# A change to a kernel

A Trainium2 kernel in Tile. Each change is traced through the code before it is run; then its result is given, and at the end why.

## The inputs

From the reference program:

~~~python
D_MODEL = 1024
BATCH = 1
SEQ = 1024
DEPTH = 1
DEC_BATCH = 8
DEC_SEQ = 8
PAST_LEN = 8192
PAGE_SIZE = 128
N_META = 16
D_CONV = D_MODEL
D_POOL = D_MODEL
CONV_WIDTH = 31
POOL_WINDOWS = (2, 4, 8, 16)
N_POOL_GROUPS = len(POOL_WINDOWS)
POOL_GROUP = D_POOL // N_POOL_GROUPS
POOL_MAX = max(POOL_WINDOWS)
CONV_BUF = CONV_WIDTH - 1
POOL_BUF = POOL_MAX - 1
RMS_EPS = 1e-6
LN_EPS = 1e-5
SPLITS = (D_CONV, D_CONV, D_CONV, D_POOL, D_POOL, D_MODEL, D_MODEL)
D_IN = sum(SPLITS)
kernel_name = "gated_conformer_conv_multiscale_pool_decoder_step"
_drawn_inputs = setup_inputs
def setup_inputs(seed: int = 0) -> dict:
    key = jax.random.key(seed)
    ks = jax.random.split(key, 20)
    f32 = jnp.float32
    nrm = lambda k, s, sc: jax.random.normal(k, s, f32) * sc
    return {
        'x_prompt': nrm(ks[0], (BATCH, SEQ, D_MODEL), 1.0),
        'x_sample': nrm(ks[1], (DEC_BATCH, DEC_SEQ, D_MODEL), 1.0),
        'state_conv': nrm(ks[2], (DEPTH, DEC_BATCH, CONV_BUF, D_CONV), 0.5),
        'state_pool': nrm(ks[3], (DEPTH, DEC_BATCH, POOL_BUF, D_POOL), 1.0),
        'meta_tokens': nrm(ks[4], (N_META, D_MODEL), 1.0),
        'norm_g': 1.0 + nrm(ks[5], (DEPTH, D_MODEL), 0.1),
        'w_in': nrm(ks[6], (DEPTH, D_MODEL, D_IN), D_MODEL ** -0.5),
        'conv_w': nrm(ks[7], (DEPTH, CONV_WIDTH, D_CONV), CONV_WIDTH ** -0.5),
        'conv_b': nrm(ks[8], (DEPTH, D_CONV), 0.01),
        'ln_g': 1.0 + nrm(ks[9], (DEPTH, D_CONV), 0.1),
        'ln_b': nrm(ks[10], (DEPTH, D_CONV), 0.01),
        'w_conv_out': nrm(ks[11], (DEPTH, D_CONV, D_MODEL), D_CONV ** -0.5),
        'w_pool_mix': nrm(ks[12], (DEPTH, N_POOL_GROUPS, POOL_GROUP, POOL_GROUP), POOL_GROUP ** -0.5),
        'pool_scale': 1.0 + nrm(ks[13], (DEPTH, D_POOL), 0.1),
        'w_pool_out': nrm(ks[14], (DEPTH, D_POOL, D_MODEL), D_POOL ** -0.5),
        'w_out': nrm(ks[15], (DEPTH, D_MODEL, D_MODEL), D_MODEL ** -0.5),
        'final_g': 1.0 + nrm(ks[16], (D_MODEL,), 0.1),
    }
def setup_inputs(seed=0):
    import zlib
    import numpy as np
    out = dict(_drawn_inputs(seed))
    spreads = {}
    factors = {'conv_b': 8.0, 'ln_b': 30.904}
    for name, (base, spread) in spreads.items():
        noise = np.random.default_rng([zlib.crc32(name.encode()), seed]).standard_normal(out[name].shape)
        drawn = base * np.exp(spread * noise) if base else spread * noise
        out[name] = __import__('jax').numpy.asarray(drawn.astype(out[name].dtype))
    for name, factor in factors.items():
        out[name] = (out[name] * factor).astype(out[name].dtype)
    return out
~~~

## The kernel

This version passes the check below. Parts that the changes do not touch are left out, as marked.

~~~python
from collections import deque
from contextlib import ExitStack
import concourse.bass as bass
import concourse.tile as tile
from concourse import mybir
from concourse._compat import with_exitstack
F32 = mybir.dt.float32
F32R = mybir.dt.float32r
AF = mybir.ActivationFunctionType
ALU = mybir.AluOpType
AX = mybir.AxisListType
P = 128
D = 1024
NK = D // P
NQ = NK // 2
META = 16
SEQ = 1024
TP = META + SEQ
DB, DS = 8, 8
TS = DB * DS
TALL = TP + TS
N1 = TALL // 3
T2 = TALL - META
CW = 31
CB = CW - 1
PB = 15
HM, HP, HS = META // 2, SEQ // 2, TS // 2
HT = HM + HP + HS
H2 = HP + HS
UNITS1 = ((0, HT // 2), (HT // 2, HT))
UNITS2 = ((HM, HM + H2 // 2), (HM + H2 // 2, HT))
UNITS3 = ((0, H2 // 2), (H2 // 2, H2))
ES = CB + DS
PS = PB + DS
# ... lines 35 to 44 stand in the diff
ON_DVE = ("q4",)
def t_op(n):
    return 0.22 + n / 960
VG, GG, SG, PG, PSG, GAG, GBG = (8 * i for i in range(7))
OFF_NG, OFF_CB, OFF_LG, OFF_LB, OFF_PS, OFF_CW = 0, 8, 16, 24, 32, 40
NPAR = 40 + NK * CW
@with_exitstack
def hybrid_trunk_kernel(
    ctx: ExitStack,
    tc: tile.TileContext,
    xT: bass.AP,
    xres: bass.AP,
    sconv: bass.AP,
    spool: bass.AP,
# ... lines 59 to 61 left out
    w_in: bass.AP,
    w_co: bass.AP,
    w_mix: bass.AP,
# ... lines 65 to 70 left out
    o_cs: bass.AP,
    o_ps: bass.AP,
):
    nc = tc.nc
    act, dve, pe, pool, sp = nc.scalar, nc.vector, nc.tensor, nc.gpsimd, nc.sync
    const = ctx.enter_context(tc.tile_pool(name="const", bufs=1))
    wp = ctx.enter_context(tc.tile_pool(name="wp", bufs=1))
    sl = ctx.enter_context(tc.tile_pool(name="sl", bufs=NSLOT))
    sm = ctx.enter_context(tc.tile_pool(name="sm", bufs=2))
    dram = ctx.enter_context(tc.tile_pool(name="dram", bufs=1, space=bass.MemoryType.DRAM))
    ps2 = ctx.enter_context(tc.tile_pool(name="ps2", bufs=4, space=bass.MemoryType.PSUM))
    def slot(name, shape=(T2,), dt=F32):
        return sl.tile([P, *shape], dt, tag="slot", name=name, bufs=NSLOT)
    def bank2(name):
        return ps2.tile([P, 2, 512], F32, tag="bank2", name=name, bufs=4)
    ctx.enter_context(tc.manual_schedule(engines={e.engine for e in (act, dve, pe, pool, sp)}))
    pv = const.tile([P, NPAR], F32, name="pv")
    ones32 = const.tile([P, P], F32, name="ones32")
    ones = const.tile([P, P], F32R, name="ones")
    pool.memset(ones32, 1.0 / D)
    pool.tensor_copy(ones, ones32)
    def col(off, i):
        return pv[:, off + i : off + i + 1]
    def split(dst_h, dst_l, src):
        act.copy(dst_h, src)
        dve.tensor_tensor(dst_l, src, dst_h.bitcast(F32), ALU.subtract)
    def split_dma(dst_h, dst_l, src):
        act.copy(dst_h, src)
        act.mul(dst_l, dst_h.bitcast(F32), -1.0)
        pool.dma_start(out=dst_l, in_=src, accum_op=ALU.add)
    def half_raw(name):
        return wp.tile([P, NQ, P], F32, tag="ws", name=name, bufs=NWS)
    def op_tile(name, shape):
        return wp.tile([P, *shape], F32R, tag="wop", name=name, bufs=NOP)
    def half(name, n=HT, dt=F32):
        return wp.tile([P, n], dt, tag="z", name=name, bufs=NZ, padded_shape=[P, HT])
    def half2(name, n):
        return half(name, n).rearrange("p (a b) -> p a b", a=2)
    def v3(ap, n):
        return ap.rearrange("p (a b) -> p a b", b=n)
    def gemm(out, w, xs, units, ks, first, last):
        for k in ks:
            for i, (a, b) in enumerate(((0, 0), (0, 1), (1, 0))):
                for u, (lo, hi) in enumerate(units):
                    pe.matmul(
                        out[:, u, : hi - lo],
                        w(k, a),
                        xs(k, b)[:, lo:hi],
                        start=first and k == ks[0] and i == 0,
                        stop=last and k == ks[-1] and i == 2,
                        skip_group_check=True,
                    )
    due = []
    clock = {"pe": 0.0, "dve": 0.0, "step": 0}
    def defer(steps, run):
        due.append((clock["step"] + steps, run))
    def step(us):
        clock["step"] += 1
        clock["pe"] += us
        for x in [x for x in due if x[0] <= clock["step"]]:
            due.remove(x)
            x[1]()
    def refine(r, a, t):
        dve.tensor_tensor(t, r, r, ALU.mult)
# ... lines 135 to 142 stand in the diff
            for u in range(2):
                c = slice(u * n // 2, (u + 1) * n // 2)
                for i in range(2):
                    pe.matmul(ps[:, u, : n // 2], ones, hl[i][:, half, c], start=(i == 0), stop=(i == 1))
            act.copy(v3(out[:, half], n // 2), ps[:, :, : n // 2])
        return out
    def inv_root(a, n, eps, name):
        r, t = slot(f"ir_{name}", (2, n)), slot(f"it_{name}", (2, n))
        dve.tensor_scalar(t, a, eps, None, ALU.add)
        act.activation(r, t, AF.Ln)
        act.activation(r, r, AF.Exp, scale=-0.5)
        act.activation(t, r, AF.Square)
        dve.scalar_tensor_tensor(t, a, eps, t, ALU.add, ALU.mult)
        dve.tensor_scalar(t, t, -0.5, 1.5, ALU.mult, ALU.add)
        dve.tensor_tensor(r, r, t, ALU.mult)
        return r
    xs = [slot(f"x{k}", (2, HT)) for k in range(NK)]
    xg = [[slot(f"xg{h}{k}", (2, HT), F32R) for k in range(NK)] for h in range(2)]
    def scale_x(k, h, c):
        src = xs[k][:, h, c]
        hi, lo = xg[h][k][:, 0, c], xg[h][k][:, 1, c]
        act.mul(hi, src, col(OFF_NG, k))
        dve.scalar_tensor_tensor(lo, src, col(OFF_NG, k), hi.bitcast(F32), ALU.mult, ALU.subtract)
    warm = bank2("warm")
    for _ in range(WARM):
        pe.matmul(warm[:, 0, :P], ones32, ones32, start=True, stop=True)
    NF = 4
    d_raw = dram.tile([NK, P, 2, HT], F32, name="d_raw")
    w_raw = [[half_raw(f"raw_p{i}{b}") for b in range(2)] for i in range(NX)]
    ws = []
    for i in range(NX):
        ws.append([op_tile(f"w{s}_p{i}", (NK, P)) if i < 3 else slot(f"w{s}_p{i}", (NK, P), F32R) for s in "hl"])
# ... lines 175 to 180 left out
        sp.dma_start(out=raw_part(i, lo, hi), in_=w_in[PG + i][:, lo:hi])
# ... lines 182 to 184 left out
        sp.dma_start(out=xs[k][:, h, c], in_=xT[k, :, h * HT + c.start : h * HT + c.stop])
    for lo, hi in cuts:
# ... lines 187 to 196 left out
        for lo in (0, NQ):
# ... lines 198 to 200 left out
    def keep_raw(j, h, ps):
        z = half(f"rawp{j}{h}")
        act.copy(v3(z, HT // 2), ps[:, :, : HT // 2])
        act.dma_start(out=d_raw[j][:, h], in_=z)
# ... lines 205 to 215 left out
    outs = [bank2(f"pp{i}0") for i in range(NF)]
    for lo, hi in cuts:
# ... lines 218 to 228 left out
    for i in range(NF, NX):
        for lo in (0, NQ):
            split_first(i, lo, lo + NQ)
    for k in range(NK):
        scale_x(k, 1, full)
    def squares(ks):
        for k in ks:
            if k == 0:
                act.activation(xsum, xs[0], AF.Square)
            else:
                sq = slot(f"xsq{k}", (2, HT))
                act.activation(sq, xs[k], AF.Square)
                dve.tensor_tensor(xsum, xsum, sq, ALU.add)
    squares((0, 1))
    for i in range(NF):
        keep_raw(i, 0, outs[i])
    for i in range(NF, NX):
        ps = bank2(f"pp{i}0")
        plain(ps, ws[i], 0, every)
        outs.append(ps)
    squares((2, 3, 4, 5, 6, 7))
    for i in range(NF, NX):
        keep_raw(i, 0, outs[i])
    def plain1(i):
        outs[i] = bank2(f"pp{i}1")
        plain(outs[i], ws[i], 1, every)
    plain1(0)
    xtot = totals(xsum, HT, "x")
    rms = inv_root(xtot, HT, RMS_EPS, "x")
    keep_raw(0, 1, outs[0])
    hx = [[], []]
    def split_x(h, ks, how):
        for k in ks:
# ... lines 262 to 283 stand in the diff
    def push(group, soon=False):
        todo.insert(1 if soon and todo else len(todo), deque(group))
    def fill(until=None):
        while todo and (until is None or clock["dve"] < until):
            if not todo[0]:
                todo.popleft()
                continue
            cost, run = todo[0].popleft()
            clock["dve"] += cost
            run()
    class Block:
        def __init__(self, src, name):
            self.name, self.src = name, src
        def load(self):
            self.raw = [half_raw(f"raw{b}_{self.name}") for b in range(2)]
            for b in range(2):
                sp.dma_start(out=self.raw[b], in_=self.src[:, b * NQ : (b + 1) * NQ])
        def split(self, how=split_dma):
            self.op = []
            for b in range(2):
                o = op_tile(f"w{b}_{self.name}", (2, NQ, P))
                how(o[:, 0], o[:, 1], self.raw[b])
                self.op.append(o)
        def __call__(self, k, s):
            return self.op[k // NQ][:, s, k % NQ]
    class Weights:
        def __init__(self, src, name):
            self.name = name
            a, b, c, d = (x[:, i * NQ : (i + 1) * NQ] for x in src for i in range(2))
            self.src = {"a": ("a", a), "q3": ("c", c), "q2": ("d", d), "b": ("b", b)}
            self.raw, self.op = {}, {}
        def load(self, what):
            if what in self.src:
                key, src = self.src[what]
                self.raw[key] = half_raw(f"{key}_{self.name}")
                sp.dma_start(out=self.raw[key], in_=src)
        def sum(self, what):
# ... lines 321 to 325 left out
        def split(self, what):
            o = op_tile(f"wo{what}_{self.name}", (2, NQ, P))
            if what in ON_DVE:
                split(o[:, 0], o[:, 1], self.raw[what])
                spend(512)
            else:
                split_dma(o[:, 0], o[:, 1], self.raw[what])
            self.op[what] = o
    queue = []
    def prepare(t):
        for lead, f in (
            (LEAD_LOAD, Weights.load),
            (LEAD_SUM, Weights.sum),
            (LEAD_SPLIT, Weights.split),
# ... lines 340 to 343 left out
    def product(out, w, t, units, first, last):
        prepare(clock["t"])
        gemm(out, lambda k, s: w[:, s, k], lambda k, s: t[k][:, s], units, tuple(range(NQ)), first, last)
        clock["t"] += 1
        step(T_PRODUCT)
    def seven(w, units, put):
        n = units[0][1] - units[0][0]
        name = w.name
        def product_of(out, what, t, first, last):
            product(out, w.op.pop(what), t_ops[t], units, first, last)
        def keep(what):
            z = half2(f"{what}_{name}", 2 * n)
            act.copy(z, x[:, :, :n])
            return z
# ... lines 358 to 369 stand in the diff
        fill(clock["pe"])
        product_of(y, "b", "21", False, True)
        put(0, 0, y[:, :, :n])
        fill(clock["pe"])
        product_of(x, "q1", "T1", False, False)
        c4 = keep("c4")
        fill(clock["pe"])
        yield
        fill(clock["pe"] - t_op(2 * n))
        dve.scalar_tensor_tensor(c4, v[:, :, :n], -1.0, c4, ALU.mult, ALU.subtract)
        spend(2 * n)
        product_of(x, "q4", "22", False, True)
        put(0, 1, x[:, :, :n])
        yield
        fill(clock["pe"])
        product_of(v, "d", "T4", False, True)
        put(1, 1, c4)
        yield
        dve.scalar_tensor_tensor(c2, v[:, :, :n], -1.0, c2, ALU.mult, ALU.subtract)
# ... lines 389 to 398 stand in the diff
    def parts4(z):
        return z[:, :HM], z[:, HM : HM + HP], v3(z[:, HM + HP :], DS)
    lraw = {}
    def pool_load(j):
        if j < NK:
# ... lines 404 to 409 stand in the diff
        def start():
# ... lines 411 to 417 stand in the diff
                    e[:, META + h * HP : META + (h + 1) * HP],
                    es[:, h * DB // 2 : (h + 1) * DB // 2, PB:],
                )
                for o, r, f in zip(dst, parts4(lraw[j][h]), parts4(rms[:, h])):
                    if j < NX:
# ... lines 423 to 430 stand in the diff
            cur[2] = slot(f"pw{j}_{d}", (TP,))
            cur[3] = st.tile([P, DB, PS], F32, tag="pws", name=f"pws{j}_{d}")
            dve.tensor_tensor(cur[2][:, lo:], s[:, lo:], s[:, lo - d : TP - d], ALU.add)
# ... lines 434 to 475 stand in the diff
            Conv.more()
        @staticmethod
        def more():
            for x in chunks:
                if len(Conv.fetched) < 2 and not hasattr(x, "e"):
                    Conv.fetched.append(x)
                    x.fetch()
# ... lines 483 to 495 stand in the diff
            s = v3(self.e[:, META + k : TP + k], HP)
            if k == 0:
                self.c = slot(f"c{i}", (2, H2))
            c = self.c[:, :, :HP]
            if k == 0:
                dve.tensor_scalar(c, s, wk, col(OFF_CB, i), ALU.mult, ALU.add)
            else:
                dve.scalar_tensor_tensor(c, s, wk, c, ALU.mult, ALU.add)
        def sample(self, b):
            i = self.i
            wk = pv[:, OFF_CW + i * CW : OFF_CW + (i + 1) * CW].unsqueeze(1).to_broadcast([P, DS, CW])
            tap = half(f"tap{i}{b}", 2 * DS * CW).rearrange("p (b t k) -> p b t k", b=2, t=DS)
            for b2 in range(2):
                src = self.es[:, b + b2, : DS + CW - 1]
                win = bass.AP(src.tensor, src.offset, [src.ap[0], [1, DS], [1, CW]])
                dve.tensor_tensor(tap[:, b2], win, wk, ALU.mult)
            cs = self.c[:, :, HP:]
            o = cs[:, b // 4, b % 4 * DS : (b % 4 + 2) * DS]
            dve.tensor_reduce(o, tap.rearrange("p b t k -> p (b t) k"), AX.X, ALU.add)
            if b == DB - 2:
                dve.tensor_scalar(cs, cs, col(OFF_CB, i), None, ALU.add)
# ... lines 517 to 531 stand in the diff
            z = half(f"zp{i}{h}")
            act.copy(v3(z, HT // 2), ps)
            act.dma_start(out=d_raw[i][:, h], in_=z)
        elif kind == "g":
# ... lines 536 to 556 stand in the diff
        s3, s1, s2, s4 = (half(f"ts{i}{k}") for i in (3, 1, 2, 4))
        dve.tensor_tensor(s3, xb[:, 1], xa[:, 1], ALU.subtract)
        dve.tensor_tensor(s1, xa[:, 0], xa[:, 1], ALU.subtract)
        dve.scalar_tensor_tensor(s2, s1, -1.0, xb[:, 1], ALU.mult, ALU.subtract)
        dve.scalar_tensor_tensor(s4, s2, -1.0, xb[:, 0], ALU.mult, ALU.subtract)
        spend(HT, 4)
        for name, src in (("T3", s3), ("T2", s2), ("T1", s1), ("T4", s4)):
            t = slot(f"t{name}{k}", (2, HT), F32R)
# ... lines 565 to 571 stand in the diff
    }
    pairs = []
    for name in ORDER.split():
        for r1, r2, name, units, put in steps[name[0]](int(name[1])):
            w = Weights((r1, r2), name)
            pairs.append((w, seven(w, units, put)))
    queue.append((pairs[0][0], "a"))
    for n, (w, _) in enumerate(pairs):
        queue += [(w, x) for x in ("q3", "q2", "b", "q1")]
        if n + 1 < len(pairs):
            queue.append((pairs[n + 1][0], "a"))
        queue += [(w, x) for x in ("q4", "d")]
    def of_half(t):
        return v3(t, H2 // 2)
    def fetch_half(src, h, name):
        t = half(f"{name}{h}", H2)
        sp.dma_start(out=t, in_=src[:, h])
        return t
    def gemm_half(name, w, xs, h, nk):
        ps = bank2(f"{name}{h}")
        gemm(ps, w, lambda k, s: xs[k][h][:, s], UNITS3, tuple(range(nk)), True, True)
        return ps[:, :, : H2 // 2]
    def operand(name, src, how):
# ... lines 595 to 615 stand in the diff
    for n, (kind, i) in enumerate(blocks):
        left = len(blocks) - n
# ... lines 618 to 624 stand in the diff
            for t in range(-LEAD_LOAD, -LEAD_SPLIT):
                prepare(t)
        for h in (0, 1) if left > 1 else (1, 0):
            ps = bank2(f"p{kind}{i}{h}")
# ... lines 629 to 636 stand in the diff
                if h:
                    make_t(2, split)
                    make_t(3, split)
            if left > 1:
                fill(clock["pe"])
        if kind == "p":
            push(pool_work(i), soon=False)
# ... lines 644 to 744 stand in the diff
    def load_merge(d):
        ltb[d] = [fetch_half(d_tb[d], h, f"ltb{d}") for h in range(2)]
        lga[d] = [fetch_half(d_sga[d], h, f"lga{d}") for h in range(2)]
    def load_wo(k, tiles):
        wo[k] = []
        for n in range(2):
            raw = half_raw(f"rawo{k}{n}").rearrange("p a b -> p (a b)")
            sp.dma_start(out=raw, in_=w_out[k][:, n * 512 : (n + 1) * 512])
            t = tiles(n)
            split(t[0], t[1], raw)
            wo[k].append(t)
    def wo_op(k):
        def tiles(n):
            o = op_tile(f"wo{k}{n}", (2, 512))
            return o[:, 0], o[:, 1]
        return tiles
    def wo_slot(k):
        def tiles(n):
            o = slot(f"wo{k}{n}", (2, 512), F32R)
            return o[:, 0], o[:, 1]
        return tiles
    def wo_ws(k):
        def tiles(n):
            return [
                wp.tile([P, 512], F32R, tag="ws", name=f"wo{k}{n}{s}", bufs=NWS) for s in "hl"
            ]
        return tiles
    load_merge(0)
    for d in range(NK):
        if d + 1 < NK:
            load_merge(d + 1)
# ... lines 776 to 782 stand in the diff
            load_wo(1, wo_op(1))
        mx.append([])
        for h in range(2):
            ps = gemm_half(f"pco{d}", co[d], cx, h, NK)
            ga = lga[d][h]
            dve.tensor_tensor(of_half(ga), ps, of_half(ga), ALU.mult)
            dve.tensor_tensor(ga, ga, ltb[d][h], ALU.add)
            mx[d].append(operand(f"mx{d}{h}", ga, split))
            step(6.0)
            if d == 7 and h == 0:
                for k in range(2, 6):
                    load_wo(k, wo_slot(k))
    for k in range(6, NK):
        load_wo(k, wo_slot(k))
    fgb = slot("fgb", (D,))
    sp.dma_start(out=fgb, in_=fg.to_broadcast([P, D]))
    def finish(xr, halves_, dst, name):
# ... lines 800 to 802 left out
        sq = slot(f"sq{name}", (D,))
        for ns, add in halves_:
            add()
            c = slice(ns[0] * 512, ns[-1] * 512 + 512)
            act.activation(sq[:rows, c], xr[:, c], AF.Square, accum_out=a1 if ns[0] else a0)
            if ns[0] == 0:
                dve.tensor_scalar(a, a0, 1.0 / D, RMS_EPS, ALU.mult, ALU.add)
            else:
                dve.scalar_tensor_tensor(a, a1, 1.0 / D, a, ALU.mult, ALU.add)
            dve.tensor_tensor(xr[:, c], xr[:, c], fgb[:rows, c], ALU.mult)
# ... lines 813 to 830 left out
    def prompt_tile(i, parts_):
        lo = i % 4 * P
        xr = slot(f"xr{i}", (D,))
        sp.dma_start(out=xr, in_=xres[i * P : i * P + P])
        h, l = (lambda k, s=s: mx[k][i // 4][:, s, lo : lo + P] for s in range(2))
        def part(ns):
            def add():
                ps = bank2(f"pwo{i}_{ns[0]}")
                project(ps, ((h, 0), (h, 1), (l, 0)), ns)
                c = slice(ns[0] * 512, ns[-1] * 512 + 512)
                dve.tensor_tensor(v3(xr[:, c], 512), ps[:, : len(ns)], v3(xr[:, c], 512), ALU.add)
            return ns, add
# ... lines 843 to 849 left out
    def sample_tile():
        xr = slot("xrs", (D,))
        sp.dma_start(out=xr[:TS], in_=xres[SEQ:])
        low = slot("low", (D,))
        hl = lambda k: both[:, k * P : (k + 1) * P]
        def add():
            ps = bank2("pwos")
# ... lines 857 to 867 left out
def kernel(**inputs):
# ... lines 869 to 914 left out
    for name in _INS:
        a = data[name]
        arrays[f"in_{name}"] = a
        args.append(nc.dram_tensor(f"in_{name}", a.shape, mybir.dt.from_np(a.dtype), kind="ExternalInput").ap())
    for i, shape in enumerate(_OUTS):
        args.append(nc.dram_tensor(f"out_{i}", shape, F32, kind="ExternalOutput").ap())
# ... lines 921 to 932 left out
~~~

## The check

Each version is built for the chip and then run in the instruction-level simulator with its race detector on. The run must end, and the outputs must be finite and agree with the reference within bounds. A version can fail by a data race, a semaphore race, a deadlock, NaN or inf, wrong values, a read of memory that it has not written, or a refusal by the build. The simulator fills memory that was never written with NaN and refuses most reads of bytes that still belong to an earlier tile. Tile gives a tile its slot at its first write; tiles of one tag take their slots in the order in which the code first writes them, while other ready work may be reordered; a deadlock over slots is found when the kernel is built.

## Change 1, to the kernel above

~~~diff
--- before.py
+++ after.py
@@ -35,10 +35,10 @@
 WINDOWS = (2, 4, 8, 16)
 RMS_EPS = 1e-6
 LN_EPS = 1e-5
-NSLOT, NWS, NOP, NZ = 35, 10, 6, 8
+NSLOT, NWS, NOP, NZ = 34, 10, 6, 11
 WARM = 8
 NX = 6
-BLOCKS = "p6 p7 " + " ".join(f"g{i} v{i}" for i in range(8))
+BLOCKS = "g0 v0 p6 p7 " + " ".join(f"g{i} v{i}" for i in range(1, 8))
 ORDER = "q0 q1 q2 q3 b0 b1 b2 b3 a0 a1 a2 a3 s0 s1 s2 s3"
 LEAD_LOAD, LEAD_SUM, LEAD_SPLIT = 8, 5, 4
 T_PRODUCT = 3.0
@@ -135,8 +135,12 @@
         dve.scalar_tensor_tensor(t, t, -0.5, a, ALU.mult, ALU.mult)
         dve.scalar_tensor_tensor(r, t, 1.5, r, ALU.add, ALU.mult)
     def totals(s, n, name):
+        return total_products(total_parts(s, n, name), n, name)
+    def total_parts(s, n, name):
         hl = [slot(f"sum{x}_{name}", (2, n), F32R) for x in "hl"]
         split(hl[0], hl[1], s)
+        return hl
+    def total_products(hl, n, name):
         out = slot(f"total_{name}", (2, n))
         for half in range(2):
             ps = bank2(f"pt{half}_{name}")
@@ -262,22 +266,26 @@
             t = slot(f"hx{h}{k}", (2, HT), F32R)
             how(t[:, 0], t[:, 1], xs[k][:, h])
             hx[h].append(t)
-    for k in range(NK):
-        dve.scalar_tensor_tensor(xs[k], xs[k], col(OFF_NG, k), rms, ALU.mult, ALU.mult)
-        split_x(0, (k,), split)
+    def norm_x(ks):
+        for k in ks:
+            dve.scalar_tensor_tensor(xs[k], xs[k], col(OFF_NG, k), rms, ALU.mult, ALU.mult)
+            split_x(0, (k,), split)
     plain1(1)
+    keep_raw(1, 1, outs[1])
     plain1(2)
-    keep_raw(1, 1, outs[1])
+    norm_x((0,))
+    keep_raw(2, 1, outs[2])
+    norm_x((1, 2, 3))
+    plain1(3)
+    keep_raw(3, 1, outs[3])
+    norm_x((4, 5, 6))
+    plain1(4)
+    keep_raw(4, 1, outs[4])
+    norm_x((7,))
     split_x(1, (0, 1), split)
-    plain1(3)
-    keep_raw(2, 1, outs[2])
-    split_x(1, (2, 3), split)
-    plain1(4)
-    keep_raw(3, 1, outs[3])
-    split_x(1, (4, 5), split)
     plain1(5)
-    keep_raw(4, 1, outs[4])
-    split_x(1, (6, 7), split)
+    keep_raw(5, 1, outs[5])
+    split_x(1, (2, 3, 4, 5, 6, 7), split)
     todo = deque()
     def spend(n, count=1):
         clock["dve"] += count * t_op(n)
@@ -358,12 +366,11 @@
         x = bank2(f"px_{name}")
         product_of(x, "a", "11", True, False)
         yield
-        y = bank2(f"py_{name}")
-        act.copy(y[:, :, :n], x[:, :, :n])
-        yield
         v = bank2(f"pv_{name}")
         product_of(v, "q3", "T3", True, False)
         yield
+        y = bank2(f"py_{name}")
+        act.copy(y[:, :, :n], x[:, :, :n])
         fill(clock["pe"])
         product_of(x, "q2", "T2", False, False)
         c2 = keep("c2")
@@ -389,10 +396,9 @@
         spend(2 * n)
         put(1, 0, c2)
         fill(clock["pe"])
-    d_gate, d_sga, d_sgb, d_sa, d_c, d_tb = (
-        dram.tile([NK, P, 2, H2], F32, name=f"d_{x}") for x in ("gate", "sga", "sgb", "sa", "c", "tb")
+    d_pool, d_q, d_sga, d_sgb, d_sa, d_c, d_tb = (
+        dram.tile([NK, P, 2, H2], F32, name=f"d_{x}") for x in ("pool", "q", "sga", "sgb", "sa", "c", "tb")
     )
-    d_pool = dram.tile([NK, P, 2, 2, H2], F32, name="d_pool")
     st = ctx.enter_context(tc.tile_pool(name="st", bufs=2))
     def parts(z):
         return z[:, :HM], z[:, HM : HM + HP], z[:, HM + HP :]
@@ -404,6 +410,8 @@
             lraw[j] = [half(f"lraw{j}{h}") for h in range(2)]
             for h in range(2):
                 sp.dma_start(out=lraw[j][h], in_=d_raw[j][:, h])
+            lraw[j].append(st.tile([P, DB, PB], F32, tag="pst", name=f"pst{j}", bufs=2))
+            sp.dma_start(out=lraw[j][2], in_=spool[j])
     def pool_work(j):
         w = WINDOWS[j // 2]
         cur = []
@@ -411,7 +419,7 @@
             e = slot(f"pe{j}", (TP,))
             es = st.tile([P, DB, PS], F32, tag="pes", name=f"pes{j}", bufs=2)
             cur.extend((e, es, e, es))
-            sp.dma_start(out=es[:, :, :PB], in_=spool[j])
+            stage = lraw[j][2]
             for h in range(2):
                 dst = (
                     e[:, h * HM : (h + 1) * HM],
@@ -423,8 +431,10 @@
                         dve.tensor_tensor(o, r, f, ALU.mult)
                     else:
                         dve.tensor_copy(o, r)
+            pool.tensor_copy(es[:, :, :PB], stage)
+            pool.tensor_copy(stage, es[:, :, DS:])
             defer(2, lambda: sp.dma_start(out=o_pp[j], in_=e[:, TP - PB : TP]))
-            defer(2, lambda: sp.dma_start(out=o_ps[j], in_=es[:, :, DS:]))
+            defer(2, lambda: sp.dma_start(out=o_ps[j], in_=stage))
         def window(d):
             lo = 2 * d - 1
             s, ss = cur[2:]
@@ -434,42 +444,57 @@
             dve.tensor_tensor(cur[3][:, :, lo:], ss[:, :, lo:], ss[:, :, lo - d : PS - d], ALU.add)
         def last():
             e, es, s, ss = cur
-            dve.scalar_tensor_tensor(s[:, META:], s[:, META:], 1.0 / w, e[:, META:], ALU.mult, ALU.subtract)
-            dve.scalar_tensor_tensor(ss[:, :, PB:], ss[:, :, PB:], 1.0 / w, es[:, :, PB:], ALU.mult, ALU.subtract)
-        def out(h):
-            s, ss = cur[2:]
-            o = slot(f"poolop{j}{h}", (2, H2), F32R)
-            b = slice(h * DB // 2, (h + 1) * DB // 2)
-            split_dma(o[:, 0, :HP], o[:, 1, :HP], s[:, META + h * HP : META + (h + 1) * HP])
-            split(v3(o[:, 0, HP:], DS), v3(o[:, 1, HP:], DS), ss[:, b, PB:])
-            defer(3, lambda: sp.dma_start(out=d_pool[j][:, h], in_=o.bitcast(F32)))
+            o = slot(f"pool{j}", (2, H2))
+            dve.scalar_tensor_tensor(
+                o[:, :, :HP], v3(s[:, META:], HP), 1.0 / w, v3(e[:, META:], HP), ALU.mult, ALU.subtract
+            )
+            for h in range(2):
+                c = slice(h * DB // 2, (h + 1) * DB // 2)
+                dve.scalar_tensor_tensor(
+                    v3(o[:, h, HP:], DS), ss[:, c, PB:], 1.0 / w, es[:, c, PB:], ALU.mult, ALU.subtract
+                )
+            defer(1, lambda: sp.dma_start(out=d_pool[j], in_=o))
         work = [(0.0, lambda: pool_load(j + 1)), (2 * (t_op(HP) + 0.5), start)]
         d = 1
         while d < w:
             work.append((t_op(TP) + t_op(DB * PS), lambda d=d: window(d)))
             d *= 2
         work.append((t_op(SEQ) + t_op(TS), last))
-        for h in range(2):
-            work.append((0.25, lambda h=h: out(h)))
         return work
     def flat(z):
         return z.rearrange("p a b -> p (a b)")
-    def gate_pair(i, base, name, func, dst):
+    def gate_pair(i, base, name, func, dst, keep=None, n=H2):
         def put(b, h, z):
             o = z
             if not b:
-                o = half2(f"z{name}{i}{b}{h}", H2)
+                o = half2(f"z{name}{i}{b}{h}", n)
             act.activation(o, z, func)
-            act.dma_start(out=dst[2 * i + b][:, h], in_=flat(o))
-        return [(w_in[base + 2 * i], w_in[base + 2 * i + 1], f"{name}{i}", UNITS2, put)]
+            if keep is None:
+                act.dma_start(out=dst[2 * i + b][:, h], in_=flat(o))
+            else:
+                keep[2 * i + b, h] = flat(o)
+        return [(w_in[base + 2 * i], w_in[base + 2 * i + 1], f"{name}{i}", UNITS2 if n == H2 else UNITS1, put)]
+    glu_gate, pool_gate = {}, {}
+    def value_pair(i):
+        def put(b, h, z):
+            glu(2 * i + b, h, glu_gate.pop((2 * i + b, h)), z)
+            if (b, h) in ((0, 1), (1, 0)):
+                Conv(2 * i + b)
+        return [(w_in[VG + 2 * i], w_in[VG + 2 * i + 1], f"v{i}", UNITS1, put)]
     csum = []
-    d_e = dram.tile([NK, P, TP], F32, name="d_e")
+    d_e = dram.tile([NK, P, CB + TP], F32, name="d_e")
     d_es = dram.tile([NK, P, DB, DS], F32, name="d_es")
+    zeros = const.tile([P, CB], F32, name="zeros")
+    pool.memset(zeros, 0.0)
+    for i in range(NK):
+        sp.dma_start(out=d_e[i][:, :CB], in_=zeros)
     class Conv:
-        fetched = []
+        fetched, keep = [], False
         def __init__(self, i):
             self.i = i
             work = [(t_op(SEQ) if k else 0.75, lambda k=k: self.taps(k)) for k in range(CW)]
+            work.insert(20, (0.0, self.join))
+            work.insert(0, (0.0, self.sample_load))
             work += [(1.5, lambda b=b: self.sample(b)) for b in range(0, DB, 2)]
             push(work + [(0.0, self.store)])
             chunks.append(self)
@@ -483,13 +508,21 @@
         def fetch(self):
             i = self.i
             e = self.e = slot(f"ce{i}", (CB + TP,))
-            es = self.es = st.tile([P, DB, ES], F32, tag="ces", name=f"ces{i}", bufs=2)
-            pool.memset(e[:, :CB], 0.0)
-            sp.dma_start(out=e[:, CB:], in_=d_e[i])
-            sp.dma_start(out=es[:, :, :CB], in_=sconv[i])
-            sp.dma_start(out=es[:, :, CB:], in_=d_es[i])
+            sp.dma_start(out=e, in_=d_e[i])
             defer(3, lambda: sp.dma_start(out=o_cp[i], in_=e[:, TP : TP + CB]))
-            defer(3, lambda: sp.dma_start(out=o_cs[i], in_=es[:, :, DS:]))
+        def sample_load(self):
+            i = self.i
+            self.state = st.tile([P, DB, CB], F32, tag="cst", name=f"cst{i}", bufs=1)
+            self.new = st.tile([P, DB, DS], F32, tag="csn", name=f"csn{i}", bufs=1)
+            sp.dma_start(out=self.state, in_=sconv[i])
+            sp.dma_start(out=self.new, in_=d_es[i])
+        def join(self):
+            i, state = self.i, self.state
+            es = self.es = st.tile([P, DB, ES], F32, tag="ces", name=f"ces{i}", bufs=1)
+            pool.tensor_copy(es[:, :, :CB], state)
+            pool.tensor_copy(es[:, :, CB:], self.new)
+            pool.tensor_copy(state, es[:, :, DS:])
+            defer(1, lambda: sp.dma_start(out=o_cs[i], in_=state))
         def taps(self, k):
             i = self.i
             wk = col(OFF_CW, i * CW + k)
@@ -517,15 +550,28 @@
         def store(self):
             Conv.fetched.remove(self)
             Conv.more()
-            defer(2, self.put)
+            self.stored = not Conv.keep
+            if self.stored:
+                defer(2, self.put)
         def put(self):
-            sp.dma_start(out=d_c[self.i], in_=self.c)
+            c = self.__dict__.pop("c")
+            sp.dma_start(out=d_c[self.i], in_=c)
             if not csum:
                 csum.append(dram.tile([P, 2, H2], F32, name="d_csum"))
-                sp.dma_start(out=csum[0], in_=self.c)
+                sp.dma_start(out=csum[0], in_=c)
             else:
-                pool.dma_start(out=csum[0], in_=self.c, accum_op=ALU.add)
+                pool.dma_start(out=csum[0], in_=c, accum_op=ALU.add)
     chunks = []
+    def glu(i, h, z, ps):
+        dve.tensor_tensor(v3(z, HT // 2), ps, v3(z, HT // 2), ALU.mult)
+        spend(HT)
+        m, p, s = parts4(z)
+        def out():
+            lo = CB + META + h * HP
+            sp.dma_start(out=d_e[i][:, lo : lo + HP], in_=p)
+            sp.dma_start(out=d_e[i][:, CB + h * HM : CB + (h + 1) * HM], in_=m)
+            sp.dma_start(out=d_es[i][:, h * DB // 2 : (h + 1) * DB // 2], in_=s)
+        defer(1, out)
     sg = {}
     def put_block(kind, i, h, ps):
         if kind == "p":
@@ -536,21 +582,13 @@
             sg[h] = half(f"zg{i}{h}")
             act.activation(v3(sg[h], HT // 2), ps, AF.Sigmoid)
         else:
-            z = sg.pop(h)
-            dve.tensor_tensor(v3(z, HT // 2), ps, v3(z, HT // 2), ALU.mult)
-            spend(HT)
-            m, p, s = parts4(z)
-            def out():
-                sp.dma_start(out=d_e[i][:, META + h * HP : META + (h + 1) * HP], in_=p)
-                sp.dma_start(out=d_e[i][:, h * HM : (h + 1) * HM], in_=m)
-                sp.dma_start(out=d_es[i][:, h * DB // 2 : (h + 1) * DB // 2], in_=s)
-            defer(1, out)
+            glu(i, h, sg.pop(h), ps)
     base = {"p": PG, "g": GG, "v": VG}
     blocks = [(b[0], int(b[1])) for b in BLOCKS.split()]
     ops = [Block(w_in[base[kind] + i], f"{kind}{i}") for kind, i in blocks]
     ops[0].load()
     ops[1].load()
-    ops[0].split()
+    ops[0].split(split)
     t_ops = {"11": hx[0][:NQ], "21": hx[0][NQ:], "22": hx[1][NQ:]}
     def make_t(k, how):
         xa, xb = xs[k], xs[NQ + k]
@@ -565,7 +603,9 @@
             t_ops.setdefault(name, []).append(t)
             how(t[:, 0], t[:, 1], src)
     steps = {
-        "q": lambda i: gate_pair(i, PSG, "q", AF.Silu, d_gate),
+        "g": lambda i: gate_pair(i, GG, "g", AF.Sigmoid, None, glu_gate, HT),
+        "v": value_pair,
+        "q": lambda i: gate_pair(i, PSG, "q", AF.Silu, None, pool_gate),
         "b": lambda i: gate_pair(i, GBG, "b", AF.Sigmoid, d_sgb),
         "a": lambda i: gate_pair(i, GAG, "a", AF.Sigmoid, d_sga),
         "s": lambda i: gate_pair(i, SG, "s", AF.Silu, d_sa),
@@ -595,21 +635,44 @@
         o = slot(name, (2, H2), F32R)
         how(o[:, 0], o[:, 1], src)
         return o
-    pooled, wm = {}, {}
-    def load_pooled(j):
-        pooled[j] = [slot(f"lp{j}{h}", (2, H2), F32R) for h in range(2)]
-        for h in range(2):
-            sp.dma_start(out=pooled[j][h].bitcast(F32), in_=d_pool[j][:, h])
-    def load_mix(g):
-        raw = half_raw(f"mraw{g}")
-        sp.dma_start(out=raw.rearrange("p k c -> p (k c)"), in_=w_mix[g].rearrange("p k c -> p (k c)"))
-        wm[g] = op_tile(f"m{g}", (2, 2, 2 * P))
-        split(wm[g][:, 0], wm[g][:, 1], raw.rearrange("p (k a) c -> p k (a c)", k=2))
+    class Mix:
+        def __init__(self, g):
+            self.g = g
+            self.raw, self.x = {}, {}
+        def load(self, h):
+            for k in range(2):
+                self.raw[k, h] = fetch_half(d_pool[2 * self.g + k], h, f"lp{2 * self.g + k}")
+        def load_w(self):
+            g = self.g
+            self.wraw = half_raw(f"mraw{g}")
+            sp.dma_start(out=self.wraw.rearrange("p k c -> p (k c)"), in_=w_mix[g].rearrange("p k c -> p (k c)"))
+        def split_w(self):
+            self.w = op_tile(f"m{self.g}", (2, 2, 2 * P))
+            split(self.w[:, 0], self.w[:, 1], self.wraw.rearrange("p (k a) c -> p k (a c)", k=2))
+            spend(512)
+            del self.wraw
+        def split(self, h):
+            for k in range(2):
+                self.x[k, h] = operand(f"px{2 * self.g + k}{h}", self.raw.pop((k, h)), split)
+                spend(H2)
+        def part(self, h, i):
+            j = 2 * self.g + i
+            ps = gemm_half(
+                f"pmix{j}",
+                lambda k, s: self.w[:, s, k, i * P : (i + 1) * P],
+                [{h: self.x[k, h]} for k in range(2)],
+                h,
+                2,
+            )
+            step(1.5)
+            return j, h, ps
+        def gate(self, j, h, ps):
+            z = pool_gate.pop((j, h))
+            dve.scalar_tensor_tensor(of_half(z), ps, col(OFF_PS, j), of_half(z), ALU.mult, ALU.mult)
+            spend(H2)
+            defer(1, lambda: sp.dma_start(out=d_q[j][:, h], in_=z))
     po = [Block(w_po[d], f"po{d}") for d in range(NK)]
     co = [Block(w_co[d], f"co{d}") for d in range(NK)]
-    lgate = {}
-    def load_gate(j):
-        lgate[j] = [fetch_half(d_gate[j], h, f"lg{j}") for h in range(2)]
     pool_load(0)
     for j in range(NX):
         push(pool_work(j))
@@ -618,7 +681,8 @@
         if n + 2 < len(blocks):
             ops[n + 2].load()
         if n + 1 < len(blocks):
-            ops[n + 1].split()
+            ops[n + 1].split(split)
+            spend(512, 2)
         if left in (3, 2):
             make_t(3 - left, split_dma)
         if left == 1:
@@ -629,8 +693,6 @@
             gemm(ps, ops[n], lambda k, s: hx[h][k][:, s], UNITS1, every, True, True)
             put_block(kind, i, h, ps[:, :, : HT // 2])
             step(2 * T_PRODUCT)
-            if n == 0 and h == 0:
-                keep_raw(5, 1, outs[5])
             if left == 1:
                 for t in (-4, -3) if h else (-2, -1):
                     prepare(t)
@@ -644,101 +706,126 @@
         if kind == "v":
             Conv(i)
     clock["t"] = 0
+    names = ORDER.split()
+    first_q = names.index("q0")
+    q, qraw = [], {}
+    def load_q(j):
+        qraw[j] = [fetch_half(d_q[j], h, f"lq{j}") for h in range(2)]
+    def split_q(j):
+        q.append([operand(f"q{j}{h}", z, split) for h, z in enumerate(qraw.pop(j))])
+        spend(H2, 2)
     cur = pairs[0][1]
-    next(cur), next(cur), next(cur)
+    next(cur), next(cur)
     after = iter(())
+    mix = None
     for n in range(len(pairs)):
-        nxt = pairs[n + 1][1] if n + 1 < len(pairs) else None
+        nxt = pairs[n + 1][1] if n + 1 < len(pairs) else iter(())
+        if mix:
+            mix.split(0)
+            mix.split_w()
+            mix.load(1)
+        if n + 1 == len(pairs):
+            for j, t in enumerate((1, 1, 2, 2, 3, 4, 5, 5)):
+                if j > 1:
+                    defer(t - 2, lambda j=j: load_q(j)) if t > 2 else load_q(j)
+                defer(t, lambda j=j: split_q(j))
+            defer(1, po[0].load)
+            defer(3, po[1].load)
+            defer(5, lambda: po[0].split(split))
         next(after, None)
         next(cur)
-        if nxt:
-            next(nxt)
+        if mix:
+            mix.gate(*mix.part(0, 0))
+        next(nxt, None)
+        if mix:
+            mix.gate(*mix.part(0, 1))
+            mix.split(1)
+        next(cur)
+        if mix:
+            mix.gate(*mix.part(1, 0))
+        if 0 <= n - first_q < 4:
+            coming = Mix(n - first_q)
+            coming.load(0)
+            coming.load_w()
         else:
-            load_mix(0)
-            load_gate(0)
-            load_pooled(0)
-            load_pooled(1)
+            coming = None
+        if n + 2 == len(pairs):
+            load_q(0)
+            load_q(1)
         next(cur)
-        if nxt:
-            next(nxt)
-        next(cur)
-        if nxt:
-            next(nxt)
+        tail = mix.part(1, 1) if mix else None
+        next(nxt, None)
+        if tail:
+            mix.gate(*tail)
+        mix = coming
         after, cur = cur, nxt
     next(after, None)
-    fill()
-    load_pooled(2)
-    load_gate(1)
-    q = []
-    for j in range(NK):
-        if j + 3 < NK:
-            load_pooled(j + 3)
-        if j + 2 < NK:
-            load_gate(j + 2)
-        if j % 2 == 0 and j < 6:
-            load_mix(j // 2 + 1)
-        if j == 4:
-            po[0].load()
-            po[0].split()
-        if j == 6:
-            po[1].load()
-        g, i = j // 2, j % 2
-        q.append([])
-        for h in range(2):
-            ps = gemm_half(
-                f"pmix{j}", lambda k, s: wm[g][:, s, k, i * P : (i + 1) * P], [pooled[2 * g], pooled[2 * g + 1]], h, 2
-            )
-            z = lgate[j][h]
-            dve.scalar_tensor_tensor(of_half(z), ps, col(OFF_PS, j), of_half(z), ALU.mult, ALU.mult)
-            q[j].append(operand(f"q{j}{h}", z, split))
-            step(1.5)
-    conv = [slot(f"lc{i}", (2, H2)) for i in range(NK)]
-    lcsum = slot("lcsum", (2, H2))
-    sp.dma_start(out=lcsum, in_=csum[0])
-    cx = []
-    lsa = {}
+    Conv.keep = True
+    conv, cx, lsa, norm = {}, [], {}, {}
     def load_sa(i):
-        lsa[i] = [fetch_half(d_sa[i], h, f"lsa{i}") for h in range(2)]
-    def branch_a(i, how):
+        if i < NK:
+            lsa[i] = [fetch_half(d_sa[i], h, f"lsa{i}") for h in range(2)]
+    def load_conv(lo, hi):
+        for i in range(lo, hi):
+            if getattr(chunks[i], "stored", False):
+                conv[i] = slot(f"lc{i}", (2, H2))
+                sp.dma_start(out=conv[i], in_=d_c[i])
+    def load_sum():
+        norm["sum"] = slot("lcsum", (2, H2))
+        sp.dma_start(out=norm["sum"], in_=csum[0])
+    def sum_rest(i):
+        if not chunks[i].stored:
+            conv[i] = chunks[i].c
+            dve.tensor_tensor(norm["sum"], norm["sum"], conv[i], ALU.add)
+    def begin_totals(key, name, work):
+        parts_ = total_parts(norm[key], H2, name)
+        def run():
+            norm[name] = total_products(parts_, H2, name)
+            push(work)
+        defer(1, run)
+    def centre(i):
+        if i < NK:
+            dve.tensor_tensor(conv[i], conv[i], norm["mean"], ALU.subtract)
+            norm[i] = slot("vsum" if i == 0 else f"csq{i}", (2, H2))
+            act.activation(norm[i], conv[i], AF.Square)
+        if i > 1:
+            dve.tensor_tensor(norm[0], norm[0], norm.pop(i - 1), ALU.add)
+    def root():
+        norm["rstd"] = inv_root(norm["var"], H2, LN_EPS, "c")
+        load_sa(0)
+        load_sa(1)
+    def branch_a(i):
+        load_sa(i + 2)
         cx.append([])
-        dve.tensor_tensor(conv[i], conv[i], rstd, ALU.mult)
+        dve.tensor_tensor(conv[i], conv[i], norm["rstd"], ALU.mult)
         act.activation(conv[i], conv[i], AF.Silu, bias=col(OFF_LB, i), scale=col(OFF_LG, i))
         for h in range(2):
             dve.tensor_tensor(conv[i][:, h], conv[i][:, h], lsa[i][h], ALU.mult)
-            cx[i].append(operand(f"cx{i}{h}", conv[i][:, h], how))
+            cx[i].append(operand(f"cx{i}{h}", conv[i][:, h], split))
+    finish_a = [(5.0, root)] + [(5.2, lambda i=i: branch_a(i)) for i in range(NK)]
+    squares_ = [(2.7, lambda i=i: centre(i)) for i in range(NK + 1)]
+    squares_.append((1.3, lambda: begin_totals(0, "var", finish_a)))
+    push([(1.3, lambda i=i: sum_rest(i)) for i in range(NK)] + [(1.3, lambda: begin_totals("sum", "mean", squares_))])
     for d in range(NK):
         (po + co)[d + 2].load()
         lb = [fetch_half(d_sgb[d], h, f"lb{d}") for h in range(2)]
-        if d == 0:
-            for i in range(NK):
-                sp.dma_start(out=conv[i], in_=d_c[i])
-        (po + co)[d + 1].split()
-        if d == 1:
-            mean = totals(lcsum, H2, "m")
-        if d == 5:
-            rstd = inv_root(totals(vsum, H2, "v"), H2, LN_EPS, "c")
-        if d >= 5:
-            for i in ((0, 1), (2, 3, 4), (5, 6, 7))[d - 5]:
-                load_sa(i)
+        (po + co)[d + 1].split(split)
+        spend(512, 2)
         for h in range(2):
             ps = gemm_half(f"ppo{d}", po[d], q, h, NK)
             dve.tensor_tensor(of_half(lb[h]), ps, of_half(lb[h]), ALU.mult)
+            spend(H2)
             defer(1, lambda d=d, h=h, z=lb[h]: sp.dma_start(out=d_tb[d][:, h], in_=z))
-            step(6.0)
-            if h == 1:
-                continue
-            for i in {1: (0, 1), 2: (2, 3, 4), 3: (5, 6, 7)}.get(d, ()):
-                dve.tensor_tensor(conv[i], conv[i], mean, ALU.subtract)
-                if i == 0:
-                    vsum = slot("vsum", (2, H2))
-                    act.activation(vsum, conv[i], AF.Square)
-                else:
-                    sq = slot(f"csq{i}", (2, H2))
-                    act.activation(sq, conv[i], AF.Square)
-                    dve.tensor_tensor(vsum, vsum, sq, ALU.add)
-            if d >= 5:
-                for i in ((0, 1), (2, 3, 4), (5, 6, 7))[d - 5]:
-                    branch_a(i, split if i % 2 else split_dma)
+            step(2 * T_PRODUCT)
+            if d == 0:
+                load_conv(h * 4, h * 4 + 4)
+                if h:
+                    load_sum()
+            else:
+                fill(clock["pe"])
+    while todo or due:
+        fill()
+        step(0.0)
     mx = []
     wo = {}
     ltb, lga = {}, {}
@@ -776,7 +863,7 @@
         if d + 2 < NK:
             co[d + 2].load()
         if d + 1 < NK:
-            co[d + 1].split(split_dma if d < 4 else split)
+            co[d + 1].split(split)
         if d == 6:
             load_wo(0, wo_ws(0))
         if d == 7:
~~~

### Trace

1. The hunks, in order.
- NSLOT goes 35 to 34 and NZ goes 8 to 11. `BLOCKS` now begins "g0 v0 p6 p7".
- `totals` is divided into `total_parts` and `total_products`.
- The `norm_x`/`keep_raw` order changes.
- `seven` loses one yield, and the copy into y moves after product q3.
- `d_gate` goes, `d_q` comes, and `d_pool` becomes [NK, P, 2, H2].
- `pool_load` gains an SP load into new tag "pst" (bufs=2). `start` copies it on GpSimd and defers its store.
- `last` writes a slot tile.
- `gate_pair` can keep its z tiles in SBUF.
- `d_e` gains CB zero columns. `Conv` gets tags "cst", "csn" and "ces" (bufs=1).
- `glu` is factored out. The class `Mix` replaces the pooled loop, `load_q`/`split_q` feed the `po` products, and the norm work becomes queued tasks.

2. Space. One slot is 2 x 552 x 4 = 4416 B.
- After: slots 34 x 4416 = 150144, ws 20480, wop 24576, z 11 x 2208 = 24288, const 1152 + 512 + 512 + 128 = 2304.
- The st pool: pes 1472, pws 1472, pst 960, ces 1216, cst 960, csn 256, so 6336.
- The sum is 228128 B against 229376 B, leaving 1248 B for sm, whose tiles are unprinted, and for every reserve together.
- The same sum before is 224832 B, above 212992 (208 KiB), so the builder evidently does not hold this kernel to that usable figure from the Trainium skill. The fit is tight but no overflow is shown.

3. Generator calls. The yields now fall after a; after q3; after q2, b and q1; after q4; after d.
- Two initial `next(cur)` give a and q3. One trip gives q2, b, q1, then the next a, q4, d, then the next q3.
- The queue holds a, then q3, q2, b, q1, next a, q4, d. The two sequences agree, so each `w.op.pop` finds its operand.

4. PSUM, four "bank2" tiles. On a trip with `mix`, x1 and v1 are live, then y1, which ends with `put(0, 0, ...)`.
- Next comes the part(0,0) tile, read by its gate, then x2 and the part(0,1) tile: x1, v1, x2, ps, four in all.
- q4 then frees x1. The tail holds v1, x2, ps and v2, again four, so the count closes.

5. Shapes. `v3(s[:, META:], HP)` is 1024 as (2, 512), matching `o[:, :, :HP]`. `v3(o[:, h, HP:], DS)` is (4, 8), matching `ss[:, c, PB:]`. `es[:, :, DS:]` is 23 - 8 = 15 wide, matching stage. The GpSimd copies touch SBUF only. The seven `dram.tile` names match seven targets.

6. `q` order on the last pair. The steps are q2, b, q1, q4, d: five. `split_q` runs 0, 1 at step 1; 2, 3 at step 2; 4 at step 3; 5 at step 4; 6, 7 at step 5. `load_q(4)` runs at step 1, 5 at step 2, 6 and 7 at step 3, each before its split. The list is in index order.

7. The new tag "pst" has two buffers. Does each third tile find a released slot when SP reaches its load? The writer is
`sp.dma_start(out=lraw[j][2], in_=spool[j])`
and the last reader is
`defer(2, lambda: sp.dma_start(out=o_ps[j], in_=stage))`.
Both sit on SP, and `manual_schedule(engines=...)` lists sp, so SP keeps the order in which the code emits them.

8. The first trips, with printed numbers.
- `pool_load(0)` is called outright: pst0 is first written. Six `pool_work` groups are pushed onto an empty `todo`.
- Block g0: `spend(512, 2)` puts dve at 2 x (0.22 + 512/960) = 1.51.
- h = 0: `step(2 * T_PRODUCT)` makes step = 1 and pe = 6. `fill(6)` runs `pool_load(1)` at cost 0 (pst1, the second slot), then `start` for j = 0 at cost 2.51, dve 4.01. This defers the store of pst0 to step 1 + 2 = 3. `window(1)` costs 1.72, dve 5.73. That is below 6, so `last` runs at 1.57, dve 7.30.
- h = 1: step = 2, pe = 12. Only items due by step 2 run, so the `d_pool[0]` store is issued and the `o_ps[0]` store is not. `fill(12)` pops the empty group and runs `pool_load(2)` at cost 0: the load into pst2 is emitted on SP.
- Block v0, h = 0: step = 3. Now `o_ps[0]` from pst0 is emitted on SP.

9. The consequence. Pst2 needs the slot of pst0 or pst1.
- Pst0 is released only after its last accessor, the `o_ps[0]` store, which stands behind the pst2 load on SP.
- Pst1 is still to be read by `start` for j = 1, whose own store is deferred to step 4, also behind.
- The Trainium skill states that a semaphore wait for a DMA sits on the issuing sequencer, before dispatch. SP therefore halts at the pst2 load and never reaches the store that would free it.

10. Does a clock detail escape this? Without the 1.51 of spend, dve after `last` would be 5.79, still under 6, and `pool_load(2)` would come at step 1, earlier yet. No printed line between the two h trips of g0 calls `step` a second time. Nothing printed spends DVE time before the block loop, and a larger pe would only make `fill` go further.

11. Why did "pes", with its 2-step deferral, survive? Its third tile is written in `start(2)`, later than `pool_load(2)` by all of `start(1)`, its window and `last`. Dve is about 13.1 after `start(1)`'s group, so `start(2)` falls after step 3. The old state load went straight into es inside `start`; moving it into `pool_load` brought it one group earlier while keeping two buffers.

12. Other places, briefly. `d_e[:, :CB]` is zeroed before `fetch` reads all of `d_e[i]`. "cst" and "csn" have one buffer each with similar waits: the `o_cs` store is deferred one step after `join`, which is inserted mid-taps, so the next `sample_load` is many microseconds later.

13. Weighing. The pst cycle occurs in the first two block steps and follows from fixed SP order, so it does not depend on timing. The tight SBUF total is only possible trouble. The forecast is that the build finds a slot deadlock over "pst". The remaining doubt is whether the SP order may be relaxed by the scheduler.

Verdict before the run: it deadlocks (chance of passing: 17 in 100).

### Result

The version deadlocked.

~~~text
DeadlockException: Deadlock detected!
Tile pst2_1149 (needed by I-1150, InstDMACopy from kernel.py::414) is waiting for a slot of tag 'pst' of pool 'st' (bufs=2); all of that tag's slots are held by pst0_1006, pst1_1073.
If the tiles on a line above must be live at the same time, raise bufs= for their tag or give some of them another tag.
  line 1008, in kernel: with tile.TileContext(nc) as tc:
~~~

## Trying a fix

Steps 8 and 9 found this: pst2_1149's load, I-1150, waits for one of bufs=2 while the stores freeing pst0_1006 and pst1_1073 stand behind it on SP. Each stage store must precede the next loads. The deferred o_cs store can strand "cst" likewise if steps lag.

~~~diff
--- before.py
+++ after.py
@@ -435,5 +435,5 @@
             pool.tensor_copy(stage, es[:, :, DS:])
             defer(2, lambda: sp.dma_start(out=o_pp[j], in_=e[:, TP - PB : TP]))
-            defer(2, lambda: sp.dma_start(out=o_ps[j], in_=stage))
+            sp.dma_start(out=o_ps[j], in_=stage)
         def window(d):
             lo = 2 * d - 1
@@ -523,5 +523,5 @@
             pool.tensor_copy(es[:, :, CB:], self.new)
             pool.tensor_copy(state, es[:, :, DS:])
-            defer(1, lambda: sp.dma_start(out=o_cs[i], in_=state))
+            sp.dma_start(out=o_cs[i], in_=state)
         def taps(self, k):
             i = self.i
~~~

The store of stage j now stands in start(j), before pool_load(j + 2) in the task order, so two "pst" buffers suffice whatever the clock says; o_cs likewise precedes the next sample_load. Both stores depend only on earlier instructions, and no bytes are added. What could still show is a hidden count: 34 slots are reached exactly by the recount, "z" reaches about 10 of 11, and the "ws" raws and "sm" rest on left-out lines. Chance of passing: 73 in 100.

The patched version passed the check.

The run confirms that the build completes and the outputs agree, not on a chip. The patch cures the fault and keeps two buffers, but SP may now wait for the copies where both stores stand. The `o_cs` hunk was not tested alone. "Each stage store must precede the next loads" is too wide: only `pool_load(j + 2)` needs stage j's slot. The forecast's space counts lean on left-out lines. The recount of live "slot" and "z" tiles that it names is not printed; the run shows only that 34 and 11 buffers suffice here.

## Why change 1 failed

Where one queue kept in code order issues both the last use of a slot's old tile and the write that reuses the slot, the last use must be emitted first. The rule comes from the manual schedule, the build's refusal and Tile's giving a slot at its first write. Before the change the state load went straight into `es` inside `start`, one group later, so no state tile was taken ahead of its group and the deferred store had been emitted by the time its slot was needed.

On a chip. The build stops while the instructions are being ordered, so no program exists and nothing reaches a chip.

The trace in hindsight. Steps 7 to 9 decided it, with the queue order and the tiles that hold the slots. Step 11 mixes two versions: the 2-step deferred store out of `es` belongs to the version before the change, since here `o_ps` is stored from `stage`, while its 13.1 is the changed version's count. Its point, that the old load came one group later, stands. The result settles step 13's doubt: SP order was not relaxed. Step 8 rested on left-out lines not advancing `clock`, and step 2 left the `sm` tiles out of its sum; the patched version adds no bytes and passes, so the space held. Step 12's quick closing of "cst" and "csn" rested on pacing, and microseconds of the DVE clock are not steps: the closing loop's `fill()` runs every queued task with no `step` between them. The patched version keeps both tags with one buffer but emits the `o_cs` store at once, so the run does not test that pacing.

To carry over. When a load is moved into an earlier prefetch step, count the tiles of its tag live by then against `bufs`, and check that the deferred store releasing the oldest is emitted before the load that reuses its slot, above all when one manually ordered queue issues both.
